# A change to a kernel

A Trainium2 kernel in raw Bass. Each change is traced through the code before it is run; then its result is given, and at the end why.

## The inputs

From the reference program:

~~~python
D_MODEL = 1024
BATCH = 1
SEQ = 512
DEPTH = 1
DEC_BATCH = 1
DEC_SEQ = 64
PAST_LEN = 128
CHUNK = 64
H_M = 4
HD_M = 128
D_M = H_M * HD_M
CONV_W = 4
H_FOX = 8
HD_FOX = 64
D_FOX = H_FOX * HD_FOX
FOX_BLOCK = 128
H_MEM = 4
HD_MEM = 128
D_MEM = H_MEM * HD_MEM
N_MEM = 256
N_BRANCH = 3
SPLIT_SIZES = (D_M, D_M, D_M, D_M, H_M, H_M, D_FOX, D_FOX, D_FOX, H_FOX, D_MEM, N_BRANCH * D_MODEL)
N_IN = 4 * D_M + 2 * H_M + 3 * D_FOX + H_FOX + D_MEM + N_BRANCH * D_MODEL
PEER_HEADS = 8
PEER_DQ = 256
N_KEYS = 128
N_EXPERTS = N_KEYS * N_KEYS
PEER_TOPK = 16
PEER_BLOCK = 256
EPS = 1e-6
kernel_name = 'hybrid_mlstm_fox_peer_stream'
~~~

The reference program's inputs, by name, type and shape:

~~~text
x_prompt: float32 [1, 512, 1024]
x_sample: float32 [1, 64, 1024]
mem_prompt: float32 [1, 256, 1024]
cache_fox_k: float32 [1, 1, 128, 8, 64]
cache_fox_v: float32 [1, 1, 128, 8, 64]
cache_fox_lf: float32 [1, 1, 128, 8]
state_mlstm_c: float32 [1, 1, 4, 128, 128]
state_mlstm_n: float32 [1, 1, 4, 128]
state_mlstm_m: float32 [1, 1, 4]
state_conv: float32 [1, 1, 3, 1024]
cache_mem_k: float32 [1, 1, 256, 4, 128]
cache_mem_v: float32 [1, 1, 256, 4, 128]
norm_mix: float32 [1, 1024]
w_in: float32 [1, 1024, 7184]
conv_w: float32 [1, 4, 1024]
conv_b: float32 [1, 1024]
b_m_i: float32 [1, 4]
b_m_f: float32 [1, 4]
norm_m_head: float32 [1, 512]
b_fox_f: float32 [1, 8]
norm_mem: float32 [1, 1024]
w_mem_kv: float32 [1, 1024, 1024]
w_up_m: float32 [1, 512, 1024]
w_up_f: float32 [1, 512, 1024]
w_up_c: float32 [1, 512, 1024]
w_out: float32 [1, 1024, 1024]
norm_ffn: float32 [1, 1024]
peer_wq: float32 [1, 1024, 2048]
peer_keys: float32 [1, 8, 2, 128, 128]
peer_u: float32 [1, 16384, 1024]
peer_v: float32 [1, 16384, 1024]
norm_final: float32 [1024]
~~~

## The kernel

This version passes the check below. Parts that the changes do not touch are left out, as marked.

~~~python
from contextlib import ExitStack
import concourse.bass as bass
from concourse import mybir
F32 = mybir.dt.float32
BF16 = mybir.dt.bfloat16
U32 = mybir.dt.uint32
ALU = mybir.AluOpType
ACT = mybir.ActivationFunctionType
AX = mybir.AxisListType
P = 128
D = 1024
KT = D // P
TP, TS = 512, 64
T = TP + TS
HALF = T // 2
NTT = 5
NMEM = 256
# ... lines 18 to 22 left out
NPH = 8
NKEY = 128
TOPK = 16
NHC = NPH * 2
NCH = 128
# ... lines 28 to 30 left out
N_T, N_SMALL, N_MEMK, N_MEMV, N_MV, N_FV = 8, 1, 4, 4, 4, 4
U_T = 0
U_SMALL = U_T + N_T
U_MEMK = U_SMALL + N_SMALL
# ... lines 35 to 43 left out
U_PEER = U_WQ + NHC
U_V = U_PEER + NCH
RAW, RING = 4, 8
# ... lines 47 to 53 left out
C_MIX, C_FFN, C_FIN, C_MEM, C_HEAD, C_CW, C_CB, C_ZB, C_IB = 0, 8, 16, 24, 32, 36, 68, 76, 77
N_PAR = 78
NSP = P
TD = T - NSP
NST = TOPK * NPH
RG = 6
NFT = 4
HP = P // 2
LH = NPH // 2
BODY = RING
J_G = 6
GT = 8
V_LAST = 4
G_BODY = 7
TBLK = GT * G_BODY
NBLK = TD // TBLK
N_STEP = TD // GT
# ... lines 71 to 76 stand in the diff
N_SPLIT = 10
N_NB = 5
N_MD, N_MA = 9, 8
def attention_items():
    items = [("fox", 2 * hp + hh, qi) for hp in range(HF // 2) for qi in range(NTT) for hh in range(2)]
    return items + [("mem", h, qi) for h in range(HC) for qi in range(NTT)]
def out_slot(kind, h):
    return h // 2 if kind == "fox" else 4 + h
def columns(kind, qi):
    if kind == "mem":
        return NMEM
# ... lines 88 to 109 left out
def row_chunk(s):
    d = s - RG
    if d < 0:
        return 2 * BODY + s
    if d < 6:
        return 20 + 8 * (d // 2) + d % 2
    if d < NFT * DOTS_EARLY:
        return (J_G - 1) * BODY
    d -= NFT * DOTS_EARLY
    if d < DOTS_WAIT:
        return (J_G - 1) * BODY + 1 + d // 2
    d -= DOTS_WAIT
    during = N_STEP * DOTS_TWO // 2
    if d < during:
        return J_G * BODY + 2 + d * 2 * BODY // (DOTS_TWO * G_BODY)
    return J_END * BODY + 2 + (d - during) // 2
# ... lines 126 to 129 left out
def program(nc, a, o):
    ctx = ExitStack()
    with ctx:
# ... lines 133 to 146 left out
        ps = ctx.enter_context(nc.psum_tensor("ps", [P, 8, 512], F32))
        xT = sb("xT", [P, KT, T], F32)
        act_hi = sb("act_hi", [P, KT, T], BF16)
        act_lo = sb("act_lo", [P, KT, T], BF16)
        raw = sb("raw", [P, RAW, 1024], F32)
        w_hi = sb("w_hi", [P, RING, 1024], BF16)
        w_lo = sb("w_lo", [P, RING, 1024], BF16)
# ... lines 154 to 165 left out
        ARENA = used[0]
# ... lines 167 to 169 left out
        mem_x = place("mem_x", ARENA + 8 * T * 4, [P, KT, NMEM], F32)
        mem_sq = place("mem_sq", ARENA + 8 * T * 4 + 8192, [P, KT, NMEM], F32)
        mem_h = place("mem_h", ARENA + 8 * T * 4 + 8192, [P, KT, NMEM], F32)
        mix_h = place("mix_h", ARENA + 8 * T * 4 + 16384, [P, KT, T], F32)
# ... lines 174 to 180 left out
        mem_hi = place("mem_hi", V0, [P, KT, NMEM], BF16)
        mem_lo = place("mem_lo", V0 + 4096, [P, KT, NMEM], BF16)
        raw_hi = place("raw_hi", V0 + 8192, [P, KT, T], BF16)
        raw_lo = place("raw_lo", V0 + 8192 + KT * T * 2, [P, KT, T], BF16)
        mkT = sb("mkT", [P, HC, NMEM], F32)
        mvN = sb("mvN", [P, 2, 512], F32)
        kc = sb("kc", [P, HC, NMEM], F32)
# ... lines 188 to 191 left out
        wk = sb("wk", [P, 5, T], F32)
# ... lines 193 to 252 left out
        rowf = sb("rowf", [P, NST], F32)
        rowi = sb("rowi", [P, NST], U32)
        dots = sb("dots", [P, NST], F32)
        acts = sb("acts", [P, NST], F32)
        share = sb("share", [P, NST], F32)
        wsp = sb("wsp", [P, NST], F32)
# ... lines 259 to 279 left out
        raw_loaded = [sem(f"raw_loaded{i}") for i in range(RAW)]
        hi_ready, lo_ready, unit_used = sem("hi_ready"), sem("lo_ready"), sem("unit_used")
        mem_in, x_in, par_in, small_in, cw_in = sem("mem_in"), [sem("x_in0"), sem("x_in1")], sem("par_in"), sem("small_in"), sem("cw_in")
        keys_in = sem("keys_in")
        consts, filled = sem("consts"), sem("filled")
        n_sq, n_add, n_ssq, n_rms, n_inv = sem("n_sq"), sem("n_add"), sem("n_ssq"), sem("n_rms"), sem("n_inv")
        n_scaled, n_hi, n_lo = sem("n_scaled"), sem("n_hi"), sem("n_lo")
        t_evac, nat_evac, memk_evac = sem("t_evac"), sem("nat_evac"), sem("memk_evac")
# ... lines 288 to 318 left out
        x_hi, x_lo, r0_spread, r0_kept = sem("x_hi"), sem("x_lo"), sem("r0_spread"), sem("r0_kept")
        y_out = sem("y_out")
        items = attention_items()
        block = ctx.enter_context(nc.Block())
        @block.sync
        def _(sp):
            def load(src, slot, first, need):
                if not first:
                    sp.wait_ge(lo_ready, need)
                sp.dma_start(raw[:, slot, :], src).then_inc(raw_loaded[slot], 16)
            sp.dma_start(par[:, :], a["par"]).then_inc(par_in, 16)
# ... lines 330 to 335 stand in the diff
            for n in range(U_PEER // RAW * RAW, U_PEER):
                load(a["units"][n], n % RAW, False, n - RAW + 1)
            with sp.Fori(0, NCH // RAW) as i:
                for k in range(RAW):
                    load(a["u_units"][i * RAW + k], (U_PEER + k) % RAW, False, i * RAW + (U_PEER + k - RAW + 1))
            for k in range(GRP):
                load(a["v_units"][k], (U_V + k) % RAW, False, U_V + k - RAW + 1)
            def load_gh(g, pg, need):
                if need is not None:
                    sp.wait_ge(w_mul, need)
                sp.dma_start(Gb[pg][:, :, :, :].rearrange("e b c t -> e b (c t)"),
                             gd[:, :, bass.ds(g * GRP, GRP), :].rearrange("b e c t -> e b (c t)")).then_inc(gh_in[pg], 16)
                sp.dma_start(Hb[pg][:, :, :], hd[bass.ds(g * GRP, GRP)].rearrange("c e t -> e c t")).then_inc(gh_in[pg], 16)
            def load_group(g, pg):
                load_gh(g, pg, (g - 1) * GRP)
                for k in range(GRP):
                    load(a["v_units"][g * GRP + k], (U_V + k) % RAW, False, g * GRP + (U_V + k - RAW + 1))
            for b in range(2):
                sp.wait_ge(b_written[b], NBLK // 2 * PIECES * 16)
            for b in range(2):
                sp.wait_ge(h_written[b], 8 * (NCH - 2 * GRP))
            load_gh(0, 0, None)
            for k in range(GRP, 2 * GRP):
                load(a["v_units"][k], (U_V + k) % RAW, False, U_V + k - RAW + 1)
            load_gh(1, 1, None)
            with sp.Fori(0, (NG - 4) // 2) as i:
                for b in range(2):
                    load_group(i * 2 + 2 + b, b)
            for b in range(2):
                sp.wait_ge(h_written[b], 8 * NCH)
            for g in range(NG - 2, NG):
                load_group(g, g % 2)
            for k in range(0, KT, 2):
                sp.wait_ge(n_scaled, 2 * KT + k + 2)
                sp.dma_start(o["y"][:, k:k + 2, :], fin_y[:, k:k + 2, :]).then_inc(y_out, 16)
            sp.wait_ge(y_out, KT // 2 * 16)
        @block.gpsimd
        def _(pool):
# ... lines 374 to 389 left out
            pool.affine_select(out=maskneg[:, :], in_=maskneg[:, :], compare_op=ALU.is_ge, fill=-1e30, base=0,
                               pattern=[[-1, P]], channel_multiplier=1).then_inc(consts, 1)
            def low_half(n, k):
                pool.wait_ge(hi_ready, n + 1)
                pool.tensor_tensor(w_lo[:, k % RING, :], raw[:, k % RAW, :], w_hi[:, k % RING, :],
                                   ALU.subtract).then_inc(lo_ready, 1)
            def scaled_row(k):
                pool.wait_ge(r2_kept, 1)
                pool.tensor_tensor(proj[:, 8 + k, :], xT[:, k, :], wk[:, 1, :], ALU.mult).then_inc(xr_ready, 1)
            def scaled_low(k):
# ... lines 400 to 407 stand in the diff
                    low_half(i * RING + k, k)
            for n in range(U_WQ // RING * RING, U_PEER + RING):
                low_half(n, n)
                k = n - (U_WQ + RING + 2)
                if 0 <= k < KT:
                    scaled_row(k)
                if 2 <= k < KT + 2:
                    scaled_low(k - 2)
            def fetch(s, table, free=None):
# ... lines 417 to 422 left out
            for c in range(NCH):
                if c + RING < NCH:
                    low_half(U_PEER + RING + c, U_PEER + RING + c)
                for s in [s for s in range(NST) if row_chunk(s) == c]:
# ... lines 427 to 429 left out
            for s in range(NST):
                fetch(s, v_rows, (comb_done, s - RG + 1) if s >= RG else (dot_done, NST - (NST - 1 - s) % RG))
        @block.scalar
        def _(act):
            act.dma_start(xT[:, 0:KT // 2, :], a["xT"][:, 0:KT // 2, :]).then_inc(x_in[0], 16)
            act.dma_start(raw[:, 0, :], a["units"][0]).then_inc(raw_loaded[0], 16)
            act.dma_start(xT[:, KT // 2:KT, :], a["xT"][:, KT // 2:KT, :]).then_inc(x_in[1], 16)
# ... lines 437 to 447 left out
            def square(x, sq, ready=None, tiles=range(KT)):
                for k in tiles:
                    if ready:
                        act.wait_ge(*ready(k))
                    act.activation(sq[:, k, :], x[:, k, :], ACT.Square).then_inc(n_sq, 1)
            def root(i, out, sums):
                act.activation(warm[:, i:i + 1], epsb[:, 0:1], ACT.Sqrt)
                act.wait_ge(n_ssq, i + 1)
                act.activation(out, sums, ACT.Sqrt, bias=epsb[:, 0:1], scale=1.0 / D).then_inc(n_rms, 1)
# ... lines 457 to 460 left out
            def high_half(n, k, load_count=None):
                act.wait_ge(raw_loaded[k % RAW], load_count)
                act.activation(w_hi[:, k % RING, :], raw[:, k % RAW, :], ACT.Copy).then_inc(hi_ready, 1)
            def high_unit(n):
                if n >= RING:
                    act.wait_ge(unit_used, n - RING + 1)
                high_half(n, n, 16 * (n // RAW + 1))
            act.wait_ge(consts, 8)
            act.activation(warm[:, 3:4], epsb[:, 0:1], ACT.Sqrt)
            act.wait_ge(par_in, 16)
            for k in range(KT):
                act.wait_ge(x_in[k // (KT // 2)], 16)
                act.activation(raw_hi[:, k, :], xT[:, k, :], ACT.Copy, scale=par[:, C_MIX + k:C_MIX + k + 1]).then_inc(x_hi, 1)
                if k == 1:
                    high_unit(0)
# ... lines 476 to 496 stand in the diff
                high_unit(n + RING)
            act.wait_ge(t_evac, N_T)
            act.dma_start(o["conv_p"], proj[:, 0:KT, TP - 3:TP]).then_inc(conv_out, 16)
            act.dma_start(o["conv_s"], proj[:, 0:KT, T - 3:T]).then_inc(conv_out, 16)
            high_unit(U_SMALL + RING)
            def silu(c):
                act.wait_ge(conv_y, c + 1)
                act.activation(proj[:, c, :], wk[:, 3 + c % 2, :], ACT.Silu).then_inc(conv_done, 1)
            for q in range(N_MEMK):
                act.wait_ge(unit_used, U_MEMK + q + 1)
                act.activation(mkT[:, q, :], ps[:, 2 + q % 2, 0:NMEM], ACT.Copy).then_inc(memk_evac, 1)
# ... lines 508 to 531 left out
            def fill_out(x):
                t, half = x // 2, x % 2
                if half:
                    act.wait_ge(unit_used, U_FILL + t + 1)
                else:
                    act.wait_ge(fill_half, t + 1)
                cols = slice(half * HALF, (half + 1) * HALF)
# ... lines 539 to 547 left out
                act.activation(dst, ps[:, 6 + half, 0:HALF], ACT.Copy).then_inc(fill_evac, 1)
# ... lines 549 to 568 left out
            def head_square(h):
# ... lines 570 to 572 left out
                act.activation(wk[:, 4, :], proj[:, MK + h, :], ACT.Square).then_inc(nb_sq, 1)
            def head_roots(h):
                for half in range(2):
                    act.wait_ge(m_ssq, 2 * h + half + 1)
                    act.activation(wk[:, 4, half * HALF:(half + 1) * HALF], ps[:, 6 + half, 0:HALF], ACT.Sqrt,
# ... lines 578 to 582 left out
            for h in range(HM):
                x0 = 2 * PRE_TILES + h * (H_PIECES // 3)
                for j in range(5):
# ... lines 586 to 589 left out
                    buf = wk[0:rows, j % 2, 0:n]
                    act.activation(buf, buf, ACT.Exp).then_inc(m_exp, 1)
                    if j == 0:
                        act.wait_ge(m_dve, N_MD * h + 1)
                        act.activation(sm[:, 0, :], ps[:, 3, 0:TS], ACT.Exp, bias=m0b[:, h:h + 1]).then_inc(m_act, 1)
                        act.activation(wk[:, 2, 0:TP], ps[:, 4, :], ACT.Exp, scale=-1.0).then_inc(m_act, 1)
                        act.activation(wk[:, 2, TP:T], ps[:, 3, TS:2 * TS], ACT.Exp, scale=-1.0).then_inc(m_act, 1)
# ... lines 597 to 609 left out
                act.activation(wk[:, 3, 0:TP], ps[:, 5, :], ACT.Abs).then_inc(m_act, 1)
                act.activation(wk[:, 3, TP:T], ps[:, 3, 320:320 + TS], ACT.Abs).then_inc(m_act, 1)
# ... lines 612 to 623 left out
            def copy_turned(i):
# ... lines 625 to 629 left out
                dst = wk[:, 2 + i % 2, 0:512]
# ... lines 631 to 639 left out
            def out_high(i):
# ... lines 641 to 643 left out
                slot, n = out_slot(kind, h), P if qi < 4 else TS
# ... lines 645 to 647 left out
                act.activation(proj_b[:, slot, 0, qi * P:qi * P + n], ps[:, 4 + out_index(i) % 2, 0:n],
# ... lines 649 to 653 left out
            for i in range(len(items)):
# ... lines 655 to 659 left out
                act.activation(wk[0:n, i % 2, 0:cols], ps[0:n, i % 2, 0:cols], ACT.Exp,
# ... lines 661 to 704 left out
            def out_high(k):
                act.wait_ge(x2_ready, k + 1)
                act.activation(xg_hi[:, k, :], xT[:, k, :], ACT.Copy, scale=par[:, C_FFN + k:C_FFN + k + 1]).then_inc(n_hi, 1)
                square(xT, proj[:, 0:KT, :], None, [k])
# ... lines 709 to 714 left out
            root(2, rT[:, 0, :], ps[:, 6, 0:NFT + 1])
            def keep_half(q):
                at = slice(q // (NHC // 2) * HP, (q // (NHC // 2) + 1) * HP)
                act.wait_ge(s_ready, q + 1)
                act.activation(S3[at, q % (NHC // 2), :], ps[at, 5 + 2 * (q % 2), 0:NKEY], ACT.Copy).then_inc(half_kept, 1)
            for q in range(NHC):
                n = U_WQ + q
                act.wait_ge(unit_used, n + 1)
                if q >= 2:
                    keep_half(q - 2)
                act.activation(qr[:, q % 2, :].rearrange("p (a b) -> p a b", a=2),
                               ps[:, 2 * (q % 2):2 * (q % 2) + 2, 0:HALF], ACT.Copy).then_inc(q_evac, 1)
                if q == 1:
                    act.wait_ge(r2_spread, 1)
                    act.activation(wk[:, 1, :], ps[:, 6:8, :].rearrange("p a b -> p (a b)")[:, 0:T], ACT.Copy).then_inc(r2_kept, 1)
                high_unit(n + RING)
                k = q - 3
                if 0 <= k < KT:
                    act.wait_ge(xr_ready, k + 1)
                    g = par[:, C_FFN + k:C_FFN + k + 1]
                    act.activation(act_hi[:, k, 0:TD], proj[:, 8 + k, 0:TD], ACT.Copy, scale=g).then_inc(h_hi, 1)
# ... lines 736 to 739 left out
            def chunk(j, k, first=False):
                c = j * BODY + k
                act.wait_ge(unit_used, j * BODY + (U_PEER + k + 1))
                if not (first and k < 2):
                    act.wait_ge(h_written[k % 2], j * (16 * BODY // 2) + 16 * (k // 2))
                act.activation(hb[:, k % 2, :], ps[:, k % 2, 0:TD], ACT.Gelu_apprx_tanh).then_inc(gelu_done, 1)
                high_half(None, U_PEER + k, j * 32 + 16 * ((U_PEER + RING + k) // RAW + 1))
                act.wait_ge(gelu_done, j * BODY + (k + 1))
# ... lines 748 to 753 left out
            def two_bodies(it, first=False):
                for b in range(2):
                    for k in range(BODY):
# ... lines 757 to 761 left out
                        if k:
                            s, at = b * G_BODY + k - 1, (k - 1) * GT
                            act.wait_ge(b_prod, it * (2 * G_BODY) + (s + 1))
                            act.activation(gsb[:, b, :, at:at + GT].rearrange("p k u -> p u k"),
# ... lines 766 to 771 left out
            for k in range(BODY):
                chunk(0, k, first=True)
            with act.Fori(1, J_G - 1) as j:
                for k in range(BODY):
# ... lines 776 to 781 left out
            for k in range(BODY):
                chunk(J_G - 1, k)
            two_bodies(0, first=True)
            with act.Fori(1, NBLK // 2) as it:
                two_bodies(it)
            def w_high(c, slot):
                act.wait_ge(w_mul, c + 1)
                act.activation(W_hi[:, slot, :], wb[:, slot % 2, :], ACT.Copy).then_inc(w_hi_done, 1)
            for k in range(BODY):
                chunk(J_END, k)
# ... lines 792 to 803 stand in the diff
                for k in range(RING):
                    act.wait_ge(unit_used, i * RING + (U_V - RING + k + 1))
                    high_half(None, U_V + k, i * (16 * RING // RAW) + 16 * ((U_V + k) // RAW + 1))
                    w_high(i * RING + (k - 2), (k - 2) % RING)
            for c in range(NCH - 2, NCH):
                w_high(c, c % RING)
            square(xT, fin_sq, lambda k: (acc_done, 5 if k < 4 else k + 3))
            root(3, fin_r[:, :].rearrange("p (a b) -> p a b", a=2), ps[:, 2:4, 0:HALF])
        @block.vector
        def _(dve):
            def norm(i, x, col, rs, h, hi, lo):
                dve.wait_ge(n_rms, i + 1)
                dve.reciprocal(rs, rs).then_inc(n_inv, 1)
                dve.wait_ge(n_inv, i + 1)
                scaled(i, x, col, rs, h, hi, lo)
            def scaled(i, x, col, rs, h, hi, lo, beside=lambda k: None):
                for k in range(KT + 1):
                    beside(k)
                    if k < KT:
                        dve.scalar_tensor_tensor(out=h[:, k, :], in0=x[:, k, :], scalar=par[:, col + k:col + k + 1],
                                                 in1=rs, op0=ALU.mult, op1=ALU.mult).then_inc(n_scaled, 1)
                    if k and hi is not None:
                        dve.wait_ge(n_hi, KT * i + k)
                        dve.tensor_tensor(lo[:, k - 1, :], h[:, k - 1, :], hi[:, k - 1, :], ALU.subtract).then_inc(n_lo, 1)
            def add_square(i, k, sq):
                dve.wait_ge(n_sq, KT * i + k + 1)
# ... lines 830 to 845 stand in the diff
            def copy_tile(k):
                dve.wait_ge(unit_used, U_T + k + 1)
                dve.tensor_tensor(proj[:, k, :].rearrange("p (a b) -> p a b", a=2),
                                  ps[:, 2 * (k % 3):2 * (k % 3) + 2, 0:HALF],
# ... lines 850 to 859 stand in the diff
                copy_tile(k)
            dve.wait_ge(t_evac, N_T)
            dve.wait_ge(cw_in, 16)
            dve.tensor_copy(xs[:, :, 3:3 + TS], proj[:, 0:KT, TP:T]).then_inc(xs_ready, 1)
            dve.wait_ge(xs_ready, 1)
            rd = [0]
            def row(ins, wait=True):
                rd[0] += 1
                ins.then_inc(row_dve, 1)
                if wait:
# ... lines 870 to 872 left out
            for c in range(KT):
                y = wk[:, 3 + c % 2, :]
# ... lines 875 to 888 left out
                if c == 0:
                    dve.wait_ge(unit_used, U_SMALL + 1)
                    row(dve.tensor_scalar(two(zrow[:, :]), ps[0:40, 0:2, 0:HALF], par[0:40, C_ZB:C_ZB + 1], None,
                                          ALU.add), False)
                    row(dve.tensor_scalar(two(c_row[:, :]), ps[64:68, 0:2, 0:HALF], par[64:68, C_IB:C_IB + 1], None,
                                          ALU.add), False)
            dve.wait_ge(row_act, 3)
            row(dve.scalar_tensor_tensor(out=lsig[:, :], in0=zrow[:, :], scalar=0.0, in1=trow[:, :],
                                         op0=ALU.min, op1=ALU.subtract))
# ... lines 898 to 900 left out
            row(dve.tensor_tensor(c_row[:, :], c_row[:, :], m_row[:, :], ALU.subtract))
# ... lines 902 to 909 left out
            row(dve.tensor_tensor_scan(wk[32:40, 2, 0:192], ones[32:40, 0:1].broadcast_to((8, 192)),
                                       cum[32:40, TP:704], 0.0, ALU.mult, ALU.add))
            row(dve.tensor_scalar(cum[32:40, 0:TP], cum[32:40, 0:TP], -(FD ** 0.5), None, ALU.mult), False)
            row(dve.tensor_scalar(cum[32:40, TP:704], wk[32:40, 2, 0:192], -(FD ** 0.5), None, ALU.mult))
# ... lines 914 to 918 left out
            def head_root(h, half):
                root_ = wk[:, 4, half * HALF:(half + 1) * HALF]
                dve.wait_ge(fill_evac, norm_index(h) + half + 1)
                dve.reciprocal(root_, root_).then_inc(nb_dve, 1)
            def head_scale(h):
                out = proj[:, MK + h, :]
                dve.wait_ge(nb_dve, N_NB * h + 2)
                dve.scalar_tensor_tensor(out=out, in0=out, scalar=par[:, C_HEAD + h:C_HEAD + h + 1],
                                         in1=wk[:, 4, :], op0=ALU.mult, op1=ALU.mult).then_inc(nb_dve, 1)
# ... lines 928 to 930 left out
            def head_low(h):
                dve.wait_ge(nb_hi, h + 1)
                dve.tensor_tensor(proj_b[:, MO + h, 1, :], proj[:, MK + h, :], proj_b[:, MO + h, 0, :],
                                  ALU.subtract).then_inc(nb_dve, 1)
            n_split = [0]
            def split_cum(part):
# ... lines 937 to 946 left out
                if part < 2:
                    step(dve.tensor_tensor(rest, rest, work, ALU.subtract))
# ... lines 949 to 952 left out
            for h in range(HM):
                md = N_MD * h
                dve.wait_ge(m_bn, h + 1)
                def argument(j):
# ... lines 957 to 962 left out
                    dve.tensor_scalar(wk[0:rows, j % 2, 0:n], src, cS[0:rows, j, h:h + 1], 0.0, ALU.add,
                                      ALU.min).then_inc(m_arg, 1)
                def weigh(j):
# ... lines 966 to 968 left out
                    buf = wk[0:rows, j % 2, :]
# ... lines 970 to 994 left out
                for j in range(4):
                    dve.tensor_scalar(wk[:, 0, j * P:(j + 1) * P], ps[:, 1, j * P:(j + 1) * P], ws[:, j:j + 1], SQRT_HM,
                                      ALU.mult, ALU.mult)
                dve.tensor_scalar(wk[0:TS, 1, 0:P], ps[0:TS, 2, 0:P], ws[0:TS, 4:5], SQRT_HM, ALU.mult,
                                  ALU.mult).then_inc(m_dve, 1)
                dve.wait_ge(m_act, N_MA * h + 8)
                dve.tensor_tensor(wk[:, 3, :], wk[:, 3, :], wk[:, 2, :], ALU.max).then_inc(m_dve, 1)
                dve.wait_ge(m_dve, md + 4)
                dve.reciprocal(wk[:, 3, :], wk[:, 3, :]).then_inc(m_dve, 1)
# ... lines 1004 to 1010 left out
                dve.tensor_tensor(proj[:, MK + h, 0:TP], ps[:, 4, :], wk[:, 3, 0:TP], ALU.mult).then_inc(m_dve, 1)
                dve.tensor_tensor(proj[:, MK + h, TP:T], ps[:, 3, 256:256 + TS], wk[:, 3, TP:T], ALU.mult).then_inc(m_dve, 1)
# ... lines 1013 to 1024 left out
            def out_low(i):
# ... lines 1026 to 1028 left out
                slot, n, x = out_slot(kind, h), P if qi < 4 else TS, out_index(i)
# ... lines 1030 to 1032 left out
                dve.tensor_tensor(proj_b[:, slot, 1, qi * P:qi * P + n], ps[:, 4 + x % 2, 0:n],
                                  proj_b[:, slot, 0, qi * P:qi * P + n], ALU.subtract).then_inc(a_ol, 1)
# ... lines 1035 to 1045 left out
            for i in range(len(items)):
# ... lines 1047 to 1061 left out
                dve.tensor_scalar(wk[0:n, i % 2, 0:cols], wk[0:n, i % 2, 0:cols], st[0:n, i % 2, 2:3], None,
# ... lines 1063 to 1067 left out
            def merged_low(j):
                dve.wait_ge(g_mhi, j + 1)
                dve.tensor_tensor(mg_lo[:, j, :], proj[:, acc_slot(j), :], mg_hi[:, j, :], ALU.subtract).then_inc(g_mlo, 1)
            for r in range(N_GATE):
# ... lines 1072 to 1077 left out
                if j2:
                    dve.wait_ge(unit_used, U_MERGE + r // 2 + 1)
                else:
                    dve.wait_ge(g_ready, r // 2 + 1)
                dve.tensor_tensor(two((gate if b else acc)), ps[:, 2 * (r % 4):2 * (r % 4) + 2, 0:HALF], two(gate),
# ... lines 1083 to 1092 left out
            def out_low(k):
                dve.wait_ge(n_hi, 2 * KT + k + 1)
                dve.scalar_tensor_tensor(out=xg_lo[:, k, :], in0=xT[:, k, :], scalar=par[:, C_FFN + k:C_FFN + k + 1],
                                         in1=xg_hi[:, k, :], op0=ALU.mult, op1=ALU.subtract).then_inc(n_lo, 1)
            for j in range(KT):
                dve.wait_ge(unit_used, U_OUT + j + 1)
                dve.tensor_tensor(two(xT[:, j, :]), ps[:, 2 * (j % 2):2 * (j % 2) + 2, 0:HALF], two(xT[:, j, :]),
# ... lines 1100 to 1102 left out
                if j >= 2:
                    add_square(2, j - 1, proj)
            out_low(KT - 1)
            add_square(2, KT - 1, proj)
            dve.tensor_copy(iota16[:, :, :], iota[:, 0:TOPK].unsqueeze(2).broadcast_to((P, TOPK, P)))
            dve.wait_ge(n_rms, 3)
# ... lines 1109 to 1144 left out
            def pairs_of(i, n, vals, idx, topf_, abf_, eq_):
# ... lines 1146 to 1165 left out
                step2(dve.tensor_tensor(trip[:, 2, out].rearrange("p (k h) -> p h k", h=n), best[:, 0:n, :],
                                        best[:, 0:n, 0:1].broadcast_to((P, n, TOPK)), ALU.subtract))
# ... lines 1168 to 1176 left out
            dve.scalar_tensor_tensor(out=rowf[:, :], in0=trip[:, 0, 0:NST], scalar=float(NKEY), in1=trip[:, 1, 0:NST],
# ... lines 1178 to 1208 left out
            dve.tensor_copy(share[:, :], trip[:, 2, 0:NST])
# ... lines 1210 to 1217 left out
            dve.tensor_tensor(pair[:, 3, 0:TD], ps[:, 4, 0:TD], pair[:, 2, 0:TD], ALU.subtract).then_inc(paired, 1)
# ... lines 1219 to 1225 left out
                if s >= 2:
                    dve.wait_ge(b_prod, s - 1)
                dve.tensor_tensor(hot1[:, c, :, :, :], lanes, of(0), ALU.is_equal).then_inc(b_col, 1)
                dve.tensor_tensor(hot2[:, c, :, :, :], lanes, of(1), ALU.is_equal)
                dve.wait_ge(b_col, s + 1)
                dve.tensor_tensor(hot_hi[:, c, :, :, :], hot1[:, c, :, :, :], of(2), ALU.mult)
                dve.tensor_tensor(hot_lo[:, c, :, :, :], hot1[:, c, :, :, :], of(3), ALU.mult).then_inc(b_hot, 1)
            done = NFT * DOTS_EARLY + DOTS_WAIT
            for i in range(N_STEP):
# ... lines 1235 to 1251 stand in the diff
            def combine(s):
                if s:
                    dve.wait_ge(comb_done, s)
                dve.wait_ge(rows_in[s % RG], 16 * (s // RG + 1) + 16 * ((NST - 1 - s % RG) // RG + 1))
                dve.scalar_tensor_tensor(out=accS[:, :], in0=rows[:, s % RG, :], scalar=wsp[:, s:s + 1], in1=accS[:, :],
                                         op0=ALU.mult, op1=ALU.add).then_inc(comb_done, 1)
            def w_low(c):
                dve.wait_ge(w_hi_done, c + 1)
                dve.tensor_tensor(W_lo[:, c % RING, :], wb[:, c % 2, :], W_hi[:, c % RING, :],
                                  ALU.subtract).then_inc(w_lo_done, 1)
            for c in range(NCH):
# ... lines 1263 to 1270 left out
                if c + 2 < NCH:
                    unit_low(c + 2)
# ... lines 1273 to 1276 left out
            for d in range(KT):
                dve.wait_ge(v_ready, d + 1)
                dve.tensor_tensor(xT[:, d, 0:TD], ps[:, d, 0:TD], xT[:, d, 0:TD], ALU.add).then_inc(acc_done, 1)
                if d == 3:
                    dve.wait_ge(sp_ready, 1)
                    for x in range(2):
                        dve.tensor_tensor(xT[:, 4 * x:4 * x + 4, TD:T], ps[:, x, :].rearrange("p (a b) -> p a b", a=4),
                                          xT[:, 4 * x:4 * x + 4, TD:T], ALU.add).then_inc(acc_done, 1)
                if d >= 4:
                    add_square(3, d - 3, fin_sq)
            for k in range(KT - 3, KT - 1):
                add_square(3, k, fin_sq)
            norm(3, xT, C_FIN, fin_r[:, :], fin_y, None, None)
        @block.tensor
        def _(pe):
            def sums(i, sq, out, n):
                pe.wait_ge(n_add, (KT - 1) * (i + 1))
# ... lines 1294 to 1303 stand in the diff
                    for w, x in ((w_hi, rhs_hi), (w_hi, rhs_lo), (w_lo, rhs_hi)):
                        for half in range(halves):
                            last = pe.matmul(ps[:, bank + half, 0:n], w[:, slot, col:col + P],
                                             x(k)[:, half * n:(half + 1) * n],
                                             start=(k == 0 and w is w_hi and x is rhs_hi),
                                             stop=(k == kts - 1 and w is w_lo))
                return last
            def natural(first, u, hi, lo, frames, banks, freed=None):
                n = first + u
                pe.wait_ge(lo_ready, n + 1)
                for i, ((f0, nf), bank) in enumerate(zip(frames, banks)):
                    if freed and u == 0 and freed[i]:
                        pe.wait_ge(nat_evac, freed[i])
                    for k2 in range(2):
                        k = 2 * u + k2
                        for x, w in ((hi, w_hi), (lo, w_hi), (hi, w_lo)):
                            last = pe.matmul(ps[0:nf, bank, :], x[:, k, f0:f0 + nf],
                                             w[:, n % RING, k2 * 512:(k2 + 1) * 512],
                                             start=(k == 0 and x is hi and w is w_hi), stop=(k == KT - 1 and w is w_lo))
                last.then_inc(unit_used, 1)
            a_hi, a_lo = (lambda k: act_hi[:, k, :]), (lambda k: act_lo[:, k, :])
            pe.wait_ge(consts, 8)
            spots = [t * P for t in range(4)] + [T - P]
            row0 = ps[:, 6:8, :].rearrange("p a b -> p (a b)")
            xg0 = (lambda k: raw_hi[:, k, :]), (lambda k: raw_lo[:, k, :])
            def x_sums():
                pe.wait_ge(n_add, KT - 1)
                for t, t0 in enumerate(spots):
                    last = pe.matmul(ps[:, 6, t:t + 1], mix_sq[:, 0, t0:t0 + P], ones[:, 0:1], start=True, stop=True)
                last.then_inc(n_ssq, 1)
            def x_rows():
                pe.wait_ge(n_inv, 1)
                for t in range(4):
                    pe.matmul(row0[:, t * P:(t + 1) * P], rx[:, 1, t:t + 1].broadcast_to((P, P)), ident[:, :], start=True,
# ... lines 1338 to 1356 stand in the diff
                if q >= 2:
                    pe.wait_ge(memk_evac, q - 1)
                tile((U_MEMK + q) % RING, lambda k: mem_hi[:, k, :], lambda k: mem_lo[:, k, :], 2 + q % 2, n=NMEM,
                     halves=1, ready=None if q else KT).then_inc(unit_used, 1)
            for u in range(N_MEMV):
                natural(U_MEMV, u, mem_hi, mem_lo, [(0, P), (P, P)], [4, 5])
            frames = [(t * P, P) for t in (2, 3, 0, 1)] + [(TP, TS)]
            pe.wait_ge(memk_evac, N_MEMK)
            for u in range(N_MV):
                natural(U_MV, u, act_hi, act_lo, frames, [6, 7, 4, 5, 2], [0, 0, 1, 1, 0])
            for u in range(N_FV):
                natural(U_FV, u, act_hi, act_lo, frames, [6, 7, 4, 5, 3], [2, 3, 4, 5, 6])
            def fill(p):
                f, part = p // 3, p % 3
                n, half = U_FILL + f // 2, f % 2
                if part == 0:
                    pe.wait_ge(lo_ready, n + 1)
# ... lines 1374 to 1377 left out
                for m in range(part * PIECE, (part + 1) * PIECE):
                    k = m // 3
                    w, x = ((w_hi, act_hi), (w_hi, act_lo), (w_lo, act_hi))[m % 3]
                    last = pe.matmul(ps[:, 6 + half, 0:HALF], w[:, n % RING, k * P:(k + 1) * P],
                                     x[:, k, half * HALF:(half + 1) * HALF], start=(m == 0), stop=(m == 3 * KT - 1))
                if part == 2:
                    last.then_inc(unit_used if half else fill_half, 1)
            for p in range(6 * PRE_TILES):
                fill(p)
            def head_sums(h):
                pe.wait_ge(nb_sq, h + 1)
                for half in range(2):
                    pe.wait_ge(fill_evac, norm_index(h) + half - 1)
                    pe.matmul(ps[:, 6 + half, 0:HALF], ones[:, :], wk[:, 4, half * HALF:(half + 1) * HALF],
# ... lines 1392 to 1402 left out
            for h in range(HM):
# ... lines 1404 to 1428 left out
                for j in range(5):
                    pe.wait_ge(m_sw, 5 * h + j + 1)
                    if j < 4:
                        sw = wk[:, j % 2, 0:TP - P * j]
                        pe.matmul(ps[:, 4, P * j:TP], mv[:, j, P * h:P * (h + 1)], sw, start=(j == 0), stop=(j == 3))
                        pe.matmul(ps[:, 5, P * j:TP], ones[:, :], sw, start=(j == 0), stop=(j == 3)).then_inc(m_acc, 1)
                    else:
                        sw = wk[0:TS, 0, 0:TS]
# ... lines 1437 to 1456 left out
                for col, rhs in ((0, lambda j: mv[:, j, P * h:P * (h + 1)]), (P, lambda j: ones[:, 0:1])):
                    for j in range(4):
                        pe.matmul(ps[:, 2, col:col + (P if col == 0 else 1)], wk[:, 0, P * j:P * (j + 1)], rhs(j),
                                  start=(j == 0), stop=(j == 3))
                pe.matmul(ps[:, 2, 256:256 + P], wk[0:TS, 1, 0:P], mv[0:TS, 4, P * h:P * (h + 1)], start=True, stop=True)
                pe.matmul(ps[:, 2, 384:385], wk[0:TS, 1, 0:P], ones[0:TS, 0:1], start=True, stop=True).then_inc(m_st, 1)
# ... lines 1463 to 1485 left out
            def att_values(i):
# ... lines 1487 to 1492 left out
                for b, (s0, ns) in enumerate(blocks):
                    last = pe.transpose(ps[0:ns, 2 + i % 2, b * P:b * P + n], wk[0:n, i % 2, s0:s0 + ns], ident[0:n, 0:n])
                last.then_inc(a_tr, 1)
            def att_out(i):
# ... lines 1497 to 1505 left out
                for b, (s0, ns) in enumerate(blocks):
# ... lines 1507 to 1512 left out
                    last = pe.matmul(ps[r0:r0 + rows, 4 + x % 2, 0:n], v, wk[0:ns, 2 + i % 2, b * P:b * P + n],
# ... lines 1514 to 1537 left out
            for u in range(N_JP * NB):
                n, s0 = U_MERGE + u, branch_slot[u % NB]
                pe.wait_ge(lo_ready, n + 1)
                for j2 in range(2):
# ... lines 1542 to 1544 left out
                    last = tile(n % RING, lambda k: proj_b[:, s0 + k, 0, :], lambda k: proj_b[:, s0 + k, 1, :],
                                2 * (r % 4), kts=4, width=2 * P, c0_=j2 * P)
                    last.then_inc(unit_used if j2 else g_ready, 1)
            pe.wait_ge(g_prod, N_GATE)
            for j in range(KT):
                n = U_OUT + j
                pe.wait_ge(lo_ready, n + 1)
                if j >= 2:
                    pe.wait_ge(x2_ready, j - 1)
                tile(n % RING, lambda k: mg_hi[:, k, :], lambda k: mg_lo[:, k, :], 2 * (j % 2),
                     ready=None if j else 0, split=g_mlo).then_inc(unit_used, 1)
            def key_scores(q):
# ... lines 1557 to 1560 left out
                for t in range(NFT):
                    c0_ = (t - 1) * P if t else TD
                    pe.matmul(ps[:, 4 + 2 * (q % 2), t * P:(t + 1) * P], qr[:, q % 2, c0_:c0_ + P], keys[:, q, :],
                              start=True, stop=True)
                at = slice(q // (NHC // 2) * HP, (q // (NHC // 2) + 1) * HP)
                last = pe.matmul(ps[at, 5 + 2 * (q % 2), 0:NKEY], qr[:, q % 2, TD - HP:TD], keys[:, q, :], start=True, stop=True)
                last.then_inc(s_ready, 1)
            def token_sums():
                pe.wait_ge(n_add, (KT - 1) * 3)
                sq = proj[:, 0, :]
                for t in range(NFT):
                    c0_ = (t - 1) * P if t else TD
                    pe.matmul(ps[:, 6, t:t + 1], sq[:, c0_:c0_ + P], ones[:, 0:1], start=True, stop=True)
# ... lines 1574 to 1586 left out
            for q in range(NHC):
                n = U_WQ + q
                pe.wait_ge(lo_ready, n + 1)
                if q >= 2:
                    pe.wait_ge(q_evac, q - 1)
                tile(n % RING, *xg, 2 * (q % 2), ready=None if q else 2 * KT).then_inc(unit_used, 1)
# ... lines 1593 to 1604 left out
            def chunk(j, k, first=False):
                pe.wait_ge(lo_ready, j * BODY + (U_PEER + k + 1))
                if not (first and k < 2):
                    pe.wait_ge(gelu_done, j * BODY + (k - 1))
                tile((U_PEER + k) % RING, a_hi, a_lo, k % 2, n=TD, halves=1).then_inc(unit_used, 1)
# ... lines 1610 to 1621 left out
            def two_bodies(it, first=False):
                for b in range(2):
                    for k in range(BODY):
# ... lines 1625 to 1627 left out
            for k in range(BODY):
# ... lines 1629 to 1634 left out
            with pe.Fori(1, J_G) as j:
                for k in range(BODY):
                    chunk(j, k)
            pe.wait_ge(soft, 4)
            for c in range(3):
                for t in range(NFT - 1):
                    pe.transpose(ps[:, 2 + c, t * P:(t + 1) * P], trip[:, c, (t + 1) * P:(t + 2) * P], ident[:, :])
                for x in range(2):
                    at = slice(x * HP, (x + 1) * HP)
                    last = pe.matmul(ps[at, 2 + c, TD - HP:TD], trip[at, c, NFT * P:T], ident[at, at], start=True, stop=True)
# ... lines 1645 to 1648 left out
            with pe.Fori(J_END, NCH // BODY) as j:
                for k in range(BODY):
                    chunk(j, k)
            pe.wait_ge(b_evac, N_STEP)
            pe.wait_ge(dot_done, NST)
            pe.wait_ge(gelu_done, NCH)
            def peer_v(c, k, first=False):
                pe.wait_ge(lo_ready, c + (U_V + 1))
                pe.wait_ge(w_lo_done, c + 1)
                slot = (U_V + k) % RING
                for d in range(KT):
                    for w, x in ((w_hi, W_hi), (w_hi, W_lo), (w_lo, W_hi)):
                        ins = pe.matmul(ps[:, d, 0:TD], w[:, slot, d * P:(d + 1) * P], x[:, k, :],
                                        start=(first and w is w_hi and x is W_hi), stop=False)
                ins.then_inc(unit_used, 1)
# ... lines 1664 to 1670 left out
            pe.wait_ge(lo_ready, U_V + NCH)
            pe.wait_ge(w_lo_done, NCH)
            for d in range(KT):
                for k in range(RING - V_LAST, RING):
                    slot = (U_V + k) % RING
                    for w, x in ((w_hi, W_hi), (w_hi, W_lo), (w_lo, W_hi)):
                        ins = pe.matmul(ps[:, d, 0:TD], w[:, slot, d * P:(d + 1) * P], x[:, k, :], start=False,
                                        stop=(k == RING - 1 and w is w_lo))
                ins.then_inc(v_ready, 1)
                if d == 3:
                    pe.wait_ge(comb_done, NST)
# ... lines 1682 to 1686 left out
            pe.wait_ge(n_add, (KT - 1) * 3 + KT - 2)
            for half in range(2):
                pe.matmul(ps[:, 2 + half, 0:HALF], ones[:, :], fin_sq[:, 0, half * HALF:(half + 1) * HALF], start=True, stop=False)
            pe.wait_ge(n_sq, 4 * KT)
            for half in range(2):
                last = pe.matmul(ps[:, 2 + half, 0:HALF], ones[:, :], fin_sq[:, KT - 1, half * HALF:(half + 1) * HALF],
                                 start=False, stop=True)
            last.then_inc(n_ssq, 1)
_OUTS = {
    "y": (P, KT, T), "fk": (P, 4, T), "fv_p": (P, 4, 512), "fv_s": (TS, 512), "lf_p": (8, TP), "lf_s": (8, TS),
    "cn_p": (P, HM, P + 1), "m_p": (HM, 1), "conv_p": (P, KT, 3), "memk": (P, HC, NMEM),
    "memv": (P, 2, 512), "cn_s": (P, HM, P + 1), "m_s": (HM, 1), "conv_s": (P, KT, 3),
}
def kernel(**x):
# ... lines 1701 to 1708 left out
    def tiles(w, width=P):
        k, c = w.shape
        return w.reshape(k // P, P, c // width, width).transpose(2, 1, 0, 3).reshape(c // width, P, -1)
# ... lines 1712 to 1732 left out
    for col, name in ((C_MIX, "norm_mix"), (C_FFN, "norm_ffn"), (C_FIN, "norm_final"), (C_MEM, "norm_mem")):
# ... lines 1734 to 1738 left out
    ins = {
# ... lines 1740 to 1744 left out
        "xT": channels(np.concatenate([x["x_prompt"][0], x["x_sample"][0]]).T),
        "memT": channels(x["mem_prompt"][0].T),
# ... lines 1747 to 1769 left out
    out = (
# ... lines 1771 to 1775 left out
        r["memk"].transpose(2, 1, 0).reshape(1, 1, NMEM, HC, P),
        r["memv"].transpose(1, 0, 2).reshape(1, 1, NMEM, HC, P),
# ... lines 1778 to 1783 left out
~~~

## The check

Each version is built for the chip and then run in the instruction-level simulator with its race detector on. The run must end, and the outputs must be finite and agree with the reference within bounds. A version can fail by a data race, a semaphore race, a deadlock, NaN or inf, wrong values, a read of memory that it has not written, or a refusal by the build. The simulator fills memory that was never written with NaN and refuses most reads of bytes that still belong to an earlier tile. The race detector takes semaphore waits and drains, with what follows from them, as order. Queue order serves between TensorE's matmuls and transposes, except in the row-tile case below; on another engine it does not order a compute instruction's write after an earlier compute instruction's read, whatever the distance. It also counts as data races, when nothing orders them, two engines on one PSUM bank and 32-partition quadrant, reads included; two matmuls from different row tiles of one tiling mode into one bank and quadrant; and two Pool instructions in which different Q7 cores both read or both write the same 16 partitions, the cores being counted from each operand's start partition. A wait on an engine's compute instruction covers its earlier compute instructions. Most reads of SBUF or PSUM bytes last written under another tensor's name are refused, padding included.

## Change 1, to the kernel above

~~~diff
--- before.py
+++ after.py
@@ -71,6 +71,9 @@
 J_END = J_G + NBLK
 PIECES = 8
 N_TK = 16
+DVE_FIRST = 4
+MEM_AT = 64
+FIRST_W = {5: (0,), 6: (1,), 7: (2, 3)}
 DOTS_EARLY = 2
 DOTS_WAIT = 16
 DOTS_TWO = 3
@@ -330,6 +333,7 @@
             sp.wait_ge(x_in[1], 16)
             for n in range(1, RAW):
                 load(a["units"][n], n, True, 0)
+            sp.dma_start(mem_x[:, :, :], a["memT"]).then_inc(mem_in, 16)
             with sp.Fori(1, U_PEER // RAW) as i:
                 for k in range(RAW):
                     load(a["units"][i * RAW + k], k, False, i * RAW + k - RAW + 1)
@@ -400,8 +404,9 @@
                 pool.wait_ge(h_hi, k + 1)
                 pool.wait_ge(h_scaled, k + 1)
                 pool.tensor_tensor(act_lo[:, k, 0:TD], proj[:, 8 + k, 0:TD], act_hi[:, k, 0:TD], ALU.subtract).then_inc(h_lo, 1)
-            pool.wait_ge(lo_ready, 1)
-            for n in range(1, RING):
+            pool.wait_ge(lo_ready, DVE_FIRST)
+            pool.wait_ge(n_add, 2 * (KT - 1))
+            for n in range(DVE_FIRST, RING):
                 low_half(n, n)
             with pool.Fori(1, U_WQ // RING) as i:
                 for k in range(RING):
@@ -476,21 +481,20 @@
             for n in range(1, 4):
                 high_unit(n)
                 square(xT, mix_sq, None, range((0, 0, 3, 6)[n], (0, 3, 6, 8)[n]))
-            act.dma_start(mem_x[:, :, :], a["memT"]).then_inc(mem_in, 16)
             act.dma_start(xs[:, :, 0:3], a["conv_state"]).then_inc(cw_in, 16)
             high_unit(4)
+            act.wait_ge(mem_in, 16)
+            square(mem_x, mem_sq)
             root(0, rx[:, 0, :], ps[:, 6, 0:NTT])
             high_unit(5)
             act.wait_ge(r0_spread, 1)
             act.activation(wk[:, 1, :], ps[:, 6:8, :].rearrange("p a b -> p (a b)")[:, 0:T], ACT.Copy).then_inc(r0_kept, 1)
             high_unit(6)
             high_unit(7)
+            root(1, wk[:, 0, 0:NMEM], ps[:, 7, MEM_AT:MEM_AT + NMEM])
             high(0, mix_h, act_hi)
-            act.wait_ge(mem_in, 16)
-            square(mem_x, mem_sq)
             for n in range(RING, RING + 4):
                 high_unit(n)
-            root(1, wk[:, 0, 0:NMEM], ps[:, 6, 0:NMEM])
             high(1, mem_h, mem_hi)
             load_small()
             for n in range(U_T + 4, U_T + N_T):
@@ -792,12 +796,11 @@
                 write_piece(NBLK - 1, 1, k, N_STEP)
             for k in range(BODY):
                 chunk(J_END + 1, k)
-                if k == 5:
+                if k == 3:
                     act.wait_ge(dot_done, NST)
                     act.activation(acts[:, :], dots[:, :], ACT.Gelu_apprx_tanh).then_inc(acts_done, 1)
-                if k >= BODY - 2:
-                    for c in range(2 * (k - BODY + 2), 2 * (k - BODY + 3)):
-                        w_high(c, c)
+                for c in FIRST_W.get(k, ()):
+                    w_high(c, c)
             for c in range(GRP, RING - 2):
                 w_high(c, c)
             with act.Fori(1, NCH // RING) as i:
@@ -830,16 +833,22 @@
                 if k > 1:
                     dve.wait_ge(n_add, (KT - 1) * i + k - 1)
                 dve.tensor_tensor(sq[:, 0, :], sq[:, 0, :], sq[:, k, :], ALU.add).then_inc(n_add, 1)
+            def first_low(n):
+                dve.wait_ge(hi_ready, n + 1)
+                dve.tensor_tensor(w_lo[:, n, :], raw[:, n, :], w_hi[:, n, :], ALU.subtract).then_inc(lo_ready, 1)
             dve.wait_ge(par_in, 16)
             for k in range(KT):
                 dve.wait_ge(x_hi, k + 1)
                 dve.scalar_tensor_tensor(out=raw_lo[:, k, :], in0=xT[:, k, :], scalar=par[:, C_MIX + k:C_MIX + k + 1],
                                          in1=raw_hi[:, k, :], op0=ALU.mult, op1=ALU.subtract).then_inc(x_lo, 1)
                 if k == 1:
-                    dve.wait_ge(hi_ready, 1)
-                    dve.tensor_tensor(w_lo[:, 0, :], raw[:, 0, :], w_hi[:, 0, :], ALU.subtract).then_inc(lo_ready, 1)
+                    first_low(0)
             for k in range(1, KT):
+                if k in (1, 3, 6):
+                    first_low(1 + (1, 3, 6).index(k))
                 add_square(0, k, mix_sq)
+            for k in range(1, KT):
+                add_square(1, k, mem_sq)
             dve.wait_ge(n_rms, 1)
             dve.reciprocal(rx[:, 1, :], rx[:, 0, :]).then_inc(n_inv, 1)
             dve.wait_ge(r0_kept, 1)
@@ -850,10 +859,8 @@
                                   wk[:, 1, :].rearrange("p (a b) -> p a b", a=2), ALU.mult).then_inc(t_evac, 1)
             copy_tile(0)
             copy_tile(1)
-            scaled(0, xT, C_MIX, wk[:, 1, :], mix_h, act_hi, act_lo, lambda k: copy_tile(2) if k == 4 else None)
-            copy_tile(3)
-            for k in range(1, KT):
-                add_square(1, k, mem_sq)
+            scaled(0, xT, C_MIX, ps[:, 6:8, :].rearrange("p a b -> p (a b)")[:, 0:T], mix_h, act_hi, act_lo,
+                   lambda k: copy_tile({3: 2, 7: 3}[k]) if k in (3, 7) else None)
             copy_tile(4)
             norm(1, mem_x, C_MEM, wk[:, 0, 0:NMEM], mem_h, mem_hi, mem_lo)
             for k in range(5, N_T):
@@ -1235,17 +1242,18 @@
                 one_hots(i)
                 for s in range(done + i * DOTS_TWO // 2, done + (i + 1) * DOTS_TWO // 2):
                     dot(s)
+            def unit_low(c):
+                dve.wait_ge(hi_ready, U_V + c + 1)
+                if c == 0:
+                    dve.wait_ge(lo_ready, U_V)
+                dve.tensor_tensor(w_lo[:, (U_V + c) % RING, :], raw[:, (U_V + c) % RAW, :], w_hi[:, (U_V + c) % RING, :],
+                                  ALU.subtract).then_inc(lo_ready, 1)
             for s in range(done + N_STEP * DOTS_TWO // 2, NST):
                 dot(s)
+                if s in (NST - 6, NST - 3):
+                    unit_low((s - (NST - 6)) // 3)
             dve.wait_ge(b_prod, N_STEP)
             dve.memset(accS[:, :], 0.0).then_inc(wsp_done, 1)
-            def unit_low(c):
-                dve.wait_ge(hi_ready, U_V + c + 1)
-                dve.tensor_tensor(w_lo[:, (U_V + c) % RING, :], raw[:, (U_V + c) % RAW, :], w_hi[:, (U_V + c) % RING, :],
-                                  ALU.subtract).then_inc(lo_ready, 1)
-            dve.wait_ge(lo_ready, U_V)
-            for c in range(2):
-                unit_low(c)
             dve.wait_ge(acts_done, 1)
             dve.tensor_tensor(wsp[:, :], acts[:, :], share[:, :], ALU.mult).then_inc(wsp_done, 1)
             dve.wait_ge(wsp_done, 2)
@@ -1294,10 +1302,11 @@
                 for half in range(len(out)):
                     last = pe.matmul(out[half], ones[:, :], sq[:, 0, half * n:(half + 1) * n], start=True, stop=True)
                 last.then_inc(n_ssq, 1)
-            def tile(slot, rhs_hi, rhs_lo, bank, kts=KT, width=P, c0_=0, n=HALF, halves=2, ready=None, split=n_lo, beside=None):
+            def tile(slot, rhs_hi, rhs_lo, bank, kts=KT, width=P, c0_=0, n=HALF, halves=2, ready=None, split=n_lo, beside=()):
                 for k in range(kts):
-                    if beside and k == beside[0]:
-                        beside[1]()
+                    for at, do in beside:
+                        if at == k:
+                            do()
                     if ready is not None:
                         pe.wait_ge(split, ready + k + 1)
                     col = k * width + c0_
@@ -1338,19 +1347,19 @@
                               stop=True)
                 pe.matmul(row0[:, TP:T], rx[TS:P, 1, 4:5].broadcast_to((P - TS, P)), ident[TS:P, TS:P], start=True,
                           stop=True).then_inc(r0_spread, 1)
+            def m_sums():
+                sums(1, mem_sq, [ps[:, 7, MEM_AT:MEM_AT + NMEM]], NMEM)
             for k in range(N_T):
-                if k == 6:
-                    pe.wait_ge(r0_kept, 1)
-                    sums(1, mem_sq, [ps[:, 6, 0:NMEM]], NMEM)
                 pe.wait_ge(lo_ready, U_T + k + 1)
                 if k >= 3:
                     pe.wait_ge(t_evac, k - 2)
                 tile((U_T + k) % RING, *xg0, 2 * (k % 3), ready=None if k else 0, split=x_lo,
-                     beside={1: (6, x_sums), 2: (2, x_rows)}.get(k)).then_inc(unit_used, 1)
+                     beside={2: ((1, x_sums), (4, x_rows)), 3: ((2, m_sums),)}.get(k, ())).then_inc(unit_used, 1)
             pe.wait_ge(n_lo, KT)
             pe.wait_ge(lo_ready, U_SMALL + 1)
+            pe.wait_ge(t_evac, N_T - 1)
+            tile(U_SMALL % RING, a_hi, a_lo, 0).then_inc(unit_used, 1)
             pe.wait_ge(t_evac, N_T)
-            tile(U_SMALL % RING, a_hi, a_lo, 0).then_inc(unit_used, 1)
             pe.wait_ge(n_rms, 2)
             for q in range(N_MEMK):
                 pe.wait_ge(lo_ready, U_MEMK + q + 1)
~~~

### Trace

1. Hunks in order.
- New constants `DVE_FIRST = 4`, `MEM_AT = 64`, `FIRST_W`.
- SP: `mem_x` load moves from the Activation queue to SP, after units 1..3.
- Pool: waits `lo_ready` 4 and `n_add` 14, then makes low halves 4..7 only.
- ACT: `square(mem_x, mem_sq)` goes before `root(0)`; `root(1)` goes before `high(0, ...)` and reads bank 7, columns 64..319.
- ACT tail: `acts` at k == 3; `w_high` spread by `FIRST_W`.
- DVE start: `first_low` makes units 0..3; the mem sums move before `reciprocal`.
- DVE scaling: `rs` is now `ps[:, 6:8, :]`, 576 columns, in place of `wk[:, 1, :]`; `copy_tile` 2 and 3 sit at k = 3 and 7.
- DVE tail: `unit_low` 0 and 1 move between the last dots.
- PE: `beside` becomes a list; `x_sums` and `x_rows` fall in tile 2, `m_sums` (bank 7) in tile 3; U_SMALL waits `t_evac` 7, then 8 after it.

2. SP load of `mem_x`. The load raises `mem_in` by 16 and ACT waits `act.wait_ge(mem_in, 16)` before `square(mem_x, mem_sq)`. The bytes are ARENA+18432 to ARENA+26624, and `mem_sq` begins right after, ending where `mix_h` begins. Nothing printed writes those bytes before this point; the place of `mix_sq` is left out. The wait orders the read.

3. `lo_ready` at the start. Can two engines raise it out of order? DVE raises 1..4, `first_low` at unit 0 and then at k = 1, 3, 6 for units 1, 2, 3. Pool waits for 4 before its own first increment, so a value names one set of units. Unit 4 needs raw slot 0, which SP reloads after `lo_ready` 1; unit 7 needs slot 3 after `lo_ready` 4. That closes.

4. Could the start deadlock? PE tile 0 needs `x_lo`; tiles 1 and 2 need `lo_ready` 2 and 3, from DVE between mix sums. ACT does `high_unit(4)`, the mem squares, then `root(0)`, which waits `n_ssq` 1. In tile 2, k = 1, `x_sums` waits `n_add` 7 and raises it. DVE then does seven mem sums (`n_add` 14) fed by those squares, waits `n_rms` 1, and makes the reciprocal. Tile 2, k = 4: `x_rows` waits `n_inv` 1 and raises `r0_spread`. ACT copies banks 6 and 7 into `wk[:, 1, :]` and raises `r0_kept`. DVE waits that, then `copy_tile(0)` raises `t_evac` 1. Tile 3 waits `t_evac` 1, and `m_sums` at its k = 2 raises `n_ssq` 2, freeing `root(1)`. The chain runs to its end.

5. Bank 7 between PE and ACT's copy. `row0` covers bank 6 and columns 0..63 of bank 7; `m_sums` writes bank 7 columns 64..319. ACT's copy reads bank 7. Tile 3 starts after `pe.wait_ge(t_evac, k - 2)` = 1, which comes from `copy_tile(0)`, issued after `dve.wait_ge(r0_kept, 1)`. The write is therefore after that copy.

6. Bank 7 between PE and the new DVE read. Is `m_sums` ordered with `scaled(0, ...)`? DVE order after `r0_kept`: `copy_tile(0)`, `copy_tile(1)`, then `scaled`.
- k = 0: `beside(0)` does nothing; `scalar_tensor_tensor` reads `in1=rs`, banks 6 and 7, all 128 partitions, with no wait on PE other than `unit_used` for tile 1 from `copy_tile(1)`.
- k = 1: a second such read, and then `dve.wait_ge(n_hi, 1)`.

On PE, tile 3 needs `lo_ready` 4, `t_evac` 1 and, in `sums(1, ...)`, `n_add` 14. All three are met by DVE instructions before `copy_tile(1)`. None covers the reads at k = 0 and k = 1. PE waits on no `n_scaled` there.

In the other direction, the wait `n_hi` 1 covers ACT's earlier `root(1)`, which waited `n_ssq` 2, so reads from k = 2 onward are after `m_sums`. The first two are on neither side. The all-ones matmul writes 128 partitions of bank 7, while DVE reads 128 partitions of bank 7. The Trainium skill's PSUM page states that a collision goes by bank and 32-partition quadrant, whether the columns are disjoint or not, and the hardware does not arbitrate. This is a real unordered pair.

7. The same bank between ACT and DVE. `root(1, wk[:, 0, 0:NMEM], ps[:, 7, MEM_AT:...])` reads bank 7 after `n_ssq` 2 only. DVE reads at k = 0 and 1 come before `n_hi` 1 is waited for, and `root(1)` precedes `high(0, ...)`, so it cannot be ordered by a wait on `n_scaled` printed before it. Two reads of one bank by two engines also count. This is a second unordered pair from the same cause.

8. Does the data stay right? The `start=True` of `m_sums` clears only bits over bank 7, and the row in columns 0..63 keeps its data. Values would survive; only the access order is at fault.

9. U_SMALL. It writes banks 0 and 1; tile 6 used 2 * (6 % 3) = 0, also banks 0 and 1, and `t_evac` 7 covers its copy. Tile 7 is in banks 2 and 3, and the mem tiles that reuse them stand behind `t_evac` 8. Closed by those two waits.

10. Tile reuse early. Tile 4 (banks 2, 3) waits `t_evac` 2; tile 5 (banks 4, 5) waits 3, given by `copy_tile(2)` at k = 3; tile 6 waits 4, given at k = 7. Reaching k = 7 needs `n_hi` only, which ACT supplies after `root(1)`. No cycle.

11. The late `unit_low`. At s = NST - 6 = 122 DVE waits `hi_ready` U_V + 1, raised by `chunk(J_END + 1, 0)`, and `lo_ready` U_V, raised by Pool at c = 119. Rows Pool fetches before that go up to s = 123, whose slot is freed by dot 117, already issued. At s = 125 it needs `hi_ready` U_V + 2, from chunk k = 1, ahead of ACT's wait for `dot_done` at k = 3. No cycle shows. `w_mul` for `w_high(0)` at k = 5 rests on left-out lines.

12. Weighing. The build sees legal operands: one PSUM tensor input per DVE instruction in `scaled`. No hang shows at the start. The fault met first is step 6, joined by step 7: DVE's first two scaled rows read bank 7 with nothing ordering them against PE's memory sums or ACT's root. The race detector goes by waits, so it should report this whatever the timing. The forecast is a data race by PSUM bank conflict.

Verdict before the run: it fails with a data race (chance of passing: 6 in 100).

### Result

The version failed with a data race.

~~~text
PsumBankConflict: PSUM bank conflict (core 0): PE WRITE(ps) and the earlier DVE READ(ps) both use PSUM bank 7, partitions 0-31, and nothing orders them: the earlier instruction is DVE instruction #31 and engine PE is only synchronized with DVE instructions through #28.
Prior Instruction I-4565 : DVE TensorScalarPtr out=[dt.float32@mix_h_73_set+576:[[4608, 128], [1, 576]]] in=[dt.float32@xT_49_set+576:[[4608, 128], [1, 576]], dt.float32@par_55_set+1:[[78, 128], [1, 1]], dt.float32@ps_set+3072:[[4096, 128], [1, 576]]] op0=AluOpType.mult reverse0=False op1=AluOpType.mult reverse1=False apply_transpose=False is_tensor_scalar_addr=False is_scalar_tensor_tensor=True is_tensor_tensor_scan=False negate_second_output=False  update:S[n_scaled]++1
Current Instruction I-8749 :  PE Matmult wait:S[n_add]>=14 out=[dt.float32@ps_set+3648:[[4096, 128], [1, 256]]] in=[dt.float32@mem_sq_71_set:[[2048, 128], [1, 256]], dt.float32@ones_56_set:[[128, 128], [1, 128]]] start_tensor_calc=True stop_tensor_calc=True tile_size=(128, 128) tile_position=(0, 0)  update:S[n_ssq]++1
~~~

## Trying a fix

Step 6 found this pair: PE's Matmult waiting `n_add` 14 is `m_sums`; DVE's TensorScalarPtr at `mix_h` offset 576 is the `k = 1` row of `scaled(0, ...)`. Step 7's ACT read shares the cause. DVE must wait for `n_rms` 2, which covers both bank 7 accesses, before its first row.

~~~diff
--- before.py
+++ after.py
@@ -860,4 +860,5 @@
             copy_tile(0)
             copy_tile(1)
+            dve.wait_ge(n_rms, 2)
             scaled(0, xT, C_MIX, ps[:, 6:8, :].rearrange("p a b -> p (a b)")[:, 0:T], mix_h, act_hi, act_lo,
                    lambda k: copy_tile({3: 2, 7: 3}[k]) if k in (3, 7) else None)
~~~

`root(1)` raises `n_rms` to 2 only after `n_ssq` 2, so every scaled row follows both `m_sums` and the root's read. No cycle appears: tile 3 needs `t_evac` 1, `lo_ready` 4 and `n_add` 14, all issued before the new wait, and `high_unit(7)` needs only early low halves. PE's later writes to banks 6 and 7 follow `n_lo` 8. The remaining risk is a fault hidden in left-out lines, chiefly around the moved tail. Chance of passing: 83 in 100.

The patched version passed the check.

The run confirms that the added `n_rms` 2 wait orders DVE's first two scaled rows after `m_sums` and `root(1)`; the patched version was not run on a chip. "DVE must wait for `n_rms` 2" is too strong: `wk[:, 1, :]` as `rs` would also avoid bank 7. The patch cures the fault, keeps all hunks and gives up those two rows' overlap with the sums and root. The pass tested the hunks together, none alone.

## Why change 1 failed

The deciding rule, in the message and on the Trainium skill's PSUM page, is that two engines' accesses to one bank and quadrant need an order, disjoint columns included. Before the change `scaled(0, ...)` read the SBUF copy `wk[:, 1, :]`, and PE's memory sums waited `r0_kept`, so ACT's copy was over.

On a chip the page reports `PSUM_COLLISION` and mostly wrong reads if the accesses overlap; the overlap is likely, not run.

The trace in hindsight. The forecast of the failure was right. Step 6 decided it, and the message confirms its pair for row 1.

Two steps are false. Step 8, "Values would survive": the PSUM page says colliding readers mostly get wrong data, so disjoint columns protect nothing on a chip. Step 10, "Reaching k = 7 needs `n_hi` only": `copy_tile(2)` at k = 3 also waits `unit_used` U_T + 3; tile 2 supplies it, so no cycle follows.

Step 7's ACT and DVE pair is not named by the message but follows from the same lines; in the patched version `n_rms` 2 orders it as well. Steps 2 and 11 left `mix_sq` and `w_mul` to unprinted lines. The patched version keeps the start order of step 4, the U_SMALL hunk and the `unit_low` move, and its pass settles in the simulator that they run together without a reported fault.

To carry over. When an operand moves from an SBUF copy to the PSUM banks themselves, list every other engine's access to those banks in the quadrants that are read, before and after the new reads, and find what orders each of them against those reads, disjoint columns included.
